# A change to a kernel

A Trainium2 kernel in raw Bass. Each change is traced through the code before it is run; then its result is given, and at the end why.

## The inputs

From the reference program:

~~~python
D_MODEL = 1024
BATCH = 1
SEQ = 1024
DEPTH = 2
DEC_BATCH = 8
DEC_SEQ = 4
PAST_LEN = 2048
PAGE_SIZE = 128
D_MIX = D_MODEL
D_A = D_MIX // 2
HEAD_A = 64
N_HEADS_A = D_A // HEAD_A
LORA_W = 64
LORA_A = 64
LORA_G = 128
D_A_PROJ = 3 * D_A + LORA_W + LORA_A + LORA_G
SPLITS_A = (D_A, 2 * D_A, 3 * D_A, 3 * D_A + LORA_W, 3 * D_A + LORA_W + LORA_A)
D_B = D_MIX - D_A
S5_GROUP = 16
N_GROUPS_B = D_B // S5_GROUP
S5_STATE = 64
D_IN_AB = D_A_PROJ + D_B
HEAD_C = 128
HALF_C = HEAD_C // 2
N_HEADS_C = D_MIX // HEAD_C
SCALE_C = HALF_C ** -0.5
Q_BLOCK = 128
D_FF = 4 * D_MODEL
RMS_EPS = 1e-6
GN_EPS = 64e-5
DECAY_SCALE = math.exp(-0.5)
LAMBDA_INIT = 0.8 - 0.6 * math.exp(-0.3 * 1)
NEG_INF = -1e30
F32 = jnp.float32
kernel_name = 'hybrid_rwkv7_s5_diffattn_decoder_step'
~~~

The reference program's inputs, by name, type and shape:

~~~text
x_prompt: float32 [1, 1024, 1024]
x_sample: float32 [8, 4, 1024]
state_shift: float32 [8, 1792]
state_wkv: float32 [8, 8, 64, 64]
state_ssm_re: float32 [8, 32, 64]
state_ssm_im: float32 [8, 32, 64]
cache_k: float32 [160, 128, 8, 128]
cache_v: float32 [160, 128, 8, 128]
page_table: int32 [8, 16]
c_prompt: float32 [1, 1024]
c_sample: float32 [8, 1024]
norm_mix: float32 [2, 1024]
norm_mlp: float32 [2, 1024]
norm_f: float32 [1024]
w_ada: float32 [2, 1024, 6144]
b_ada: float32 [2, 6144]
w_out: float32 [2, 1024, 1024]
w_up: float32 [2, 1024, 4096]
w_down: float32 [2, 4096, 1024]
w_in_ab: float32 [1024, 2304]
rwkv_mu: float32 [1792]
rwkv_w0: float32 [512]
rwkv_w_up: float32 [64, 512]
rwkv_a0: float32 [512]
rwkv_a_up: float32 [64, 512]
rwkv_g_up: float32 [128, 512]
rwkv_k_k: float32 [512]
rwkv_k_a: float32 [512]
rwkv_r_k: float32 [8, 64]
rwkv_lnx_w: float32 [512]
rwkv_lnx_b: float32 [512]
s5_lam_re: float32 [32, 64]
s5_lam_im: float32 [32, 64]
s5_log_dt: float32 [32]
s5_b_re: float32 [32, 64, 16]
s5_b_im: float32 [32, 64, 16]
s5_c_re: float32 [32, 16, 64]
s5_c_im: float32 [32, 16, 64]
s5_d: float32 [32, 16]
s5_w_glu: float32 [512, 512]
s5_b_glu: float32 [512]
diff_w_qkv: float32 [1024, 3072]
diff_lq1: float32 [64]
diff_lk1: float32 [64]
diff_lq2: float32 [64]
diff_lk2: float32 [64]
diff_subln: float32 [128]
~~~

## The kernel

This version passes the check below. Parts that the changes do not touch are left out, as marked.

~~~python
import math
from contextlib import ExitStack
import numpy as np
import concourse.bass as bass
from concourse import mybir
F32 = mybir.dt.float32
I32 = mybir.dt.int32
ALU = mybir.AluOpType
ACT = mybir.ActivationFunctionType
AX = mybir.AxisListType
P = 128
D = 1024
KT = D // P
TP, NB, TS = 1024, 8, 4
NS = NB * TS
T = TP + NS
CH = T // 3
CHUNKS = [(i * CH, (i + 1) * CH) for i in range(3)]
TILES = [(i * P, P) for i in range(TP // P)] + [(TP, NS)]
N_PAIR = 4
ZT = 14
C64 = 64
N_G, G_CH, S_ST = 32, 16, 64
L8 = 8
NC8 = TP // L8
H_C, PAGE, N_PAGES, N_POOL = 8, 128, 16, 160
EPS, GN_EPS = 1e-6, 64e-5
DECAY = math.exp(-0.5)
LAM0 = 0.8 - 0.6 * math.exp(-0.3)
NEG = -1e30
TWO_PI_HI = 6.28125
TWO_PI_LO = 2 * math.pi - TWO_PI_HI
ROUND = 1.5 * 2.0 ** 23
PI_IN = 3.1415925
VEC = {}
# ... lines 36 to 39 left out
N_VEC = sum(n for _, n in VEC.values())
SH_M, SC_M, G_M, SH_F, SC_F, G_F = range(0, 48, 8)
N_ADA, ADA_FIRST = 48, 8
ADA_PAIR = (N_ADA - ADA_FIRST) // N_PAIR
ADA_BATCH = (3, 3, ADA_PAIR - 6)
AT_IN = ADA_FIRST
AT_PAIRS = AT_IN + 1
AT_U = AT_PAIRS + (2 + ADA_PAIR) * N_PAIR
AT_GLU = AT_U + 2
AT_OUT = [AT_GLU + 1, None]
AT_MLP = [AT_OUT[0] + 4, None]
AT_QKV = AT_MLP[0] + 32
AT_OUT[1] = AT_QKV + 12
AT_MLP[1] = AT_OUT[1] + 4
N_ITEMS = AT_MLP[1] + 32
def at_pair(j):
    return AT_PAIRS + (2 + ADA_PAIR) * j
def at_ada(n):
    return n if n < ADA_FIRST else at_pair((n - ADA_FIRST) // ADA_PAIR) + 2 + (n - ADA_FIRST) % ADA_PAIR
def ada_batches(j):
    n = ADA_FIRST + j * ADA_PAIR
    for count in ADA_BATCH:
        yield n, n + count
        n += count
def weight_stream(w):
    def dense(src, k0, c0, n):
        return [[(src[k0:k0 + 1024, :], c0 + i * 256, 256)] for i in range(n)]
    def mlp(layer):
        return [x for q in range(4)
                for x in dense(w["w_up"][layer], 0, q * 1024, 4) + dense(w["w_down"][layer], q * 1024, 0, 4)]
    w_in = w["w_in_ab"]
    ada = dense(w["w_ada"][0], 0, 0, 24) + dense(w["w_ada"][1], 0, 0, 24)
    items = ada[:ADA_FIRST] + dense(w_in, 0, 1536, 1)
# ... lines 73 to 79 left out
    items += dense(w["w_out"][1], 0, 0, 4) + mlp(1)
    assert len(items) == N_ITEMS
    return items
KIND = {step: kind for kind, steps in {
    "start": "step masks consts cond_sig silu vecs_turned cond_turned condT lam_dots lam_exps xin_turned xin_copied "
             "mod_sums mod_copied mod_turned mod_biased zb_zero",
    "norm": "squares squares_used std h_ready",
    "tile": "set_done set_free relu x_mid x_part x_ready hidden mixed weights_used zb_ready zb_used",
    "mix_in": "lora_ready sg_ready lw_sig a_ready g_ready kk_sq rk_prod lx e_lx e_l e_nl kk_norm gn_std s0_turned s0_copied "
              "sfin_turned sout_ready gn_sq mix_ready",
    "chunk": "tm_turned tm_ready grams gram_masked d2 d2_copied d2_copied_t d4 d4_copied d4_copied_t d8 d8_added "
             "d8_copied f4p f_level level_p1 level_copied_t q_copied "
             "level_copied level_p2 akkv m_ready rhs_ready xy xy_copied zq zq_copied tt tt_ready rw_free o_sample "
             "o_ready mb_ready tts tts_ready states_new states_final",
# ... lines 94 to 103 left out
class Ledger:
    def __init__(self, nc, ctx, known):
        self.nc, self.ctx, self.known = nc, ctx, known
        self.sems, self.count, self.at = {}, {}, {}
    def sem(self, name):
        if name not in self.sems:
            self.sems[name] = self.ctx.enter_context(self.nc.semaphore(name))
        return self.sems[name]
    def sig(self, engine, *steps, by=1):
        name = f"{engine}_{KIND.get(steps[0][0], steps[0][0])}"
        self.count[name] = self.count.get(name, 0) + by
        for step in steps:
            self.at[step] = (name, self.count[name])
        return self.sem(name), by
    def when(self, *step):
        if self.known is None:
            return self.sem("first_build"), 1
        name, value = self.known[step]
        return self.sem(name), value
    def own(self, engine, step):
        name = f"{engine}_{KIND.get(step[0], step[0])}"
        return self.sem(name), self.count[name]
class Region:
    def __init__(self, buf, size):
        self.buf, self.size, self.at = buf, size, 0
    def take(self, *shape, parts=P):
        n = int(np.prod(shape))
        assert self.at + n <= self.size, (self.at, n, self.size)
        ap = self.buf[0:parts, self.at:self.at + n]
        self.at += n
        if len(shape) == 1:
            return ap
        names = " ".join(f"d{i}" for i in range(len(shape)))
        return ap.rearrange(f"p ({names}) -> p {names}", **{f"d{i}": s for i, s in enumerate(shape)})
def mid(ap, n):
    return ap.unsqueeze(1).to_broadcast([ap.shape[0], n, ap.shape[1]])
def rep(ap, n):
    return ap.unsqueeze(len(ap.shape)).to_broadcast(list(ap.shape) + [n])
def smp(ap):
    return ap[:, TP:T].rearrange("p (b q) -> p b q", q=TS)
S5_ROWS = ("LOGDT", "LI", "DT", "AR", "AI", "MAG8", "FR", "FI", "C1", "S1", "A4R", "A4I", "P8C", "P8S", "LR", "DC",
# ... lines 145 to 147 left out
N_TILE, N_STAGE, TILE_LAG = TP // P, 13, 7
S_TM, S_D2, S_D4, S_D8, S_F, S_L1, S_L2, S_M1, S_M2, S_XY, S_ZQ, S_C0, S_C1 = range(N_STAGE)
def tile_stages():
    for slot in range(TILE_LAG * (N_TILE - 1) + N_STAGE):
        for k in range(N_TILE):
            if 0 <= slot - TILE_LAG * k < N_STAGE:
                yield k, slot - TILE_LAG * k
class Memory:
    def __init__(self, nc, ctx):
        def sb(name, shape, dt=F32):
            return ctx.enter_context(nc.sbuf_tensor(name, shape, dt))
        def tiles(buf):
            return buf[:, 0:KT * T].rearrange("p (k t) -> p k t", t=T)
        self.xbuf, self.hbuf, self.mbuf = (sb(n, [P, KT * T]) for n in ("xbuf", "hbuf", "mbuf"))
        self.xT, self.hT, self.mT = tiles(self.xbuf), tiles(self.hbuf), tiles(self.mbuf)
        self.ring = sb("ring", [P, 4, 2048])
        WORK = 15900
        work = self.work = sb("work", [P, WORK])
        self.ident, self.mean1, self.bd1 = (sb(n, [P, P]) for n in ("ident", "mean1", "bd1"))
# ... lines 167 to 176 left out
        self.eps = sb("eps", [P, 2])
        self.banks = ctx.enter_context(nc.psum_tensor("banks", [P, 8, 512], F32))
        self.spill = nc.dram_tensor("x_spill", (P, KT * T), F32, kind="Internal").ap()
        h = self.hbuf
        self.vrows = h[:, 7100:7228]
        self.brows, self.crows, self.csig = h[0:96, 0:P], h[0:9, 1024:2048], h[0:9, 6000:7024]
        self.srows = h[0:8, 2048:2048 + ZT * P]
        self.lrows = h[0:1, 4096:4352]
        self.modrow = self.mbuf[0:9, 3 * T:3 * T + 256]
        self.sq = work[:, 0:2 * T].rearrange("p (i t) -> p i t", i=2)
        self.rstd = work[:, 2 * T:3 * T]
        r = Region(work, WORK)
        self.zb = r.take(1025 + 40)
        chunkwise = Region(work[:, 8:8 + 1024], 1024)
        self.XY, self.ZTt, self.QTt = chunkwise.take(2, 2, 2, C64), chunkwise.take(2, P), chunkwise.take(2, P)
        self.lora, self.sgd = r.take(T), r.take(T)
        self.lorw = r.take(2, 512)
        self.KR = r.take(2, T)
# ... lines 195 to 263 left out
    def mask(self, i, n=P):
        return self.msk4[:, i, :] if n == NS else self.msk[:, i, :]
    def vec(self, name, i=0):
        r = VEC[name][0] + i
        return self.vecT[:, r:r + 1]
    def slot(self, n):
        return self.ring[:, n % 4, :]
    def wblock(self, n, width=256, at=0):
        return self.slot(n)[:, at:at + 8 * width].rearrange("p (k m) -> p k m", k=8)
    def page(self, n):
        return self.ring[:, (n % 8) // 2, (n % 2) * 1024:(n % 2) * 1024 + 1024]
def decoder_step(nc, a, o, known):
    with ExitStack() as ctx:
        led = Ledger(nc, ctx, known)
        m = Memory(nc, ctx)
        block = ctx.enter_context(nc.Block())
        sync_program(nc, block, led, m, a, o)
        gpsimd_program(nc, block, led, m, a, o)
        tensor_program(nc, block, led, m)
        vector_program(nc, block, led, m)
        scalar_program(nc, block, led, m)
        return led.at
def sync_program(nc, block, led, m, a, o):
    sig, when = led.sig, led.when
    @block.sync
    def _(sp):
        def load(dst, src, step):
            sp.dma_start(dst, src).then_inc(*sig("dma", step, by=16))
# ... lines 292 to 307 left out
        def weights(first, last):
            for n in range(first, last):
                if n >= 4:
                    sp.wait_ge(*when("weights_used", n - 4))
                if n == AT_OUT[1]:
                    sp.wait_ge(*when("pages_done"))
# ... lines 314 to 320 left out
        for i, (t0, n) in enumerate(TILES):
# ... lines 322 to 324 left out
            sp.dma_start(m.yrow[0:n, i % 2, :], src).then_inc(*sig(f"slot{i % 2}", ("xin", i), by=16))
        sp.wait_ge(*when("x_ready", 0))
        sp.dma_start(m.spill, m.xbuf[:, :]).then_inc(*sig("dma", ("spilled", 0), by=16))
        weights(0, AT_GLU + 1)
        sp.wait_ge(*when("mixed", 0))
        sp.dma_start(m.xbuf[:, :], m.spill).then_inc(*sig("dma", ("x_back", 0), by=16))
        weights(AT_GLU + 1, AT_QKV)
        sp.wait_ge(*when("x_ready", 1))
        sp.dma_start(m.spill, m.xbuf[:, :]).then_inc(*sig("dma", ("spilled", 1), by=16))
        weights(AT_QKV, AT_OUT[1])
        for b in range(NB):
            for kind, cache in enumerate(("cache_k", "cache_v")):
                for p in range(N_PAGES):
                    n = (b * 2 + kind) * N_PAGES + p
                    if n < 8:
                        sp.wait_ge(*when("weights_used", AT_OUT[1] - 4 + n // 2))
                    else:
                        sp.wait_ge(*when("page_used", n - 8))
# ... lines 343 to 349 left out
def gpsimd_program(nc, block, led, m, a, o):
    sig, when = led.sig, led.when
    @block.gpsimd
    def _(pool):
        def do(ins, *steps):
            steps = steps or (("step",),)
            ins.then_inc(*sig("pool", *steps))
            pool.wait_ge(*led.own("pool", steps[0]))
        def sel(ap, op, base, pattern, cm, fill=0.0):
            do(nc.gpsimd.affine_select(out=ap, in_=ap, compare_op=op, fill=fill, base=base,
                                       pattern=pattern, channel_multiplier=cm))
        def dma(dst, src, step):
            pool.dma_start(dst, src).then_inc(*sig("pooldma", step, by=16))
# ... lines 363 to 369 left out
        def block_diagonal(ap, n):
            blocks = ap.shape[1] // n
            v = ap.rearrange("p (b c) -> p b c", c=n)
            sel(v, ALU.is_ge, 0, [[-n, blocks], [0, n]], 1)
            sel(v, ALU.is_ge, n - 1, [[n, blocks], [0, n]], -1)
# ... lines 375 to 389 left out
        do(nc.gpsimd.memset(m.eps[:, 1:2], GN_EPS), ("masks",))
        pool.wait_ge(*when("h_ready", 0, 0))
        do(nc.gpsimd.memset(m.zb[:, 0:1], 0.0), ("zb_zero",))
        do(nc.gpsimd.memset(m.S0in[:, :, :], 0.0))
# ... lines 394 to 441 left out
        for i, (t0, n) in enumerate(TILES):
            def rows(t):
                return t[0, t0:t0 + n].rearrange("t h d -> t (h d)")
            def srows(t):
                return t.rearrange("b q h d -> (b q) (h d)")
            pool.wait_ge(*when("v_rows", i))
            dma(rows(o["p_v"]) if i < 8 else srows(o["s_v"]), m.V[0:n, i, :], ("out",))
        for i, (t0, n) in enumerate(TILES):
# ... lines 450 to 453 left out
        for i, (t0, n) in enumerate(TILES):
# ... lines 455 to 463 left out
def tensor_program(nc, block, led, m):
    sig, when = led.sig, led.when
    banks = m.banks
    @block.tensor
    def _(pe):
        def mm(out, lhsT, rhs, start=True, stop=True):
            return nc.tensor.matmul(out, lhsT, rhs, start=start, stop=stop)
        def tr(out, in_):
            k = in_.shape[0]
            return nc.tensor.transpose(out, in_, m.ident[0:k, 0:k])
        n_tile = [0]
        def ptile(lhs, rhs, kts=KT, used=None):
            n = n_tile[0]
            n_tile[0] += 1
            if n >= 2:
                pe.wait_ge(*when("set_free", n - 2))
            for k in range(kts):
                for c, (t0, t1) in enumerate(CHUNKS):
                    last = mm(banks[:, 3 * (n % 2) + c, 0:CH], lhs(k), rhs(k)[:, t0:t1], k == 0, k == kts - 1)
            last.then_inc(*sig("pe", ("set_done", n), *([("weights_used", used)] if used is not None else [])))
        def dense_tiles(n0, items, src):
            for n in range(n0, n0 + items):
                pe.wait_ge(*when("weights_in", n))
                for half in range(2):
                    w = m.wblock(n)[:, :, half * P:half * P + P]
                    ptile(lambda k: w[:, k, :], lambda k: src[:, k, :], used=n if half else None)
        pe.wait_ge(*when("consts"))
        pe.wait_ge(*when("params_in"))
        tr(banks[:, 0, 0:N_VEC], m.vrows[0:N_VEC, :])
        tr(banks[:, 0, 128:224], m.brows)
        for k in range(ZT):
            last = tr(banks[:, 2, k * NB:k * NB + NB], m.srows[:, k * P:k * P + P])
# ... lines 496 to 500 left out
        for i, (t0, n) in enumerate(TILES):
            pe.wait_ge(*when("xin", i))
            for half in range(2):
# ... lines 504 to 508 left out
                last.then_inc(*sig("pe", ("xin_turned", i, half)))
        def modulation(first, last):
            for n in range(first, last + 1):
                if n == first and n:
                    pe.wait_ge(*when("mod_biased", n - 1))
                elif n >= first + 2:
                    pe.wait_ge(*when("mod_biased" if n >= first + 3 else "mod_copied", n - 3 if n >= first + 3 else n - 2))
                if n < last:
                    pe.wait_ge(*when("weights_in", at_ada(n)))
                    for k in range(KT):
                        ins = mm(banks[0:9, 6 + n % 2, 0:256], m.condT[:, k, :], m.wblock(at_ada(n))[:, k, :],
                                 k == 0, k == KT - 1)
                    ins.then_inc(*sig("pe", ("mod_sums", n), ("weights_used", at_ada(n))))
                if n > first:
                    pe.wait_ge(*when("mod_copied", n - 1))
                    for h in range(2):
                        ins = tr(banks[:, 6 + n % 2, 256 + h * 16:256 + h * 16 + 9], m.modrow[:, h * P:h * P + P])
                    ins.then_inc(*sig("pe", ("mod_turned", n - 1)))
        pe.wait_ge(*when("condT"))
        pe.wait_ge(*when("lam_exps"))
        mm(banks[:, 4, 0:2], m.mean1[0:1, :], m.lam[0:1, 2:4])
        for half in range(2):
            pe.wait_ge(*when("xin_copied", 8, half))
        modulation(0, ADA_FIRST)
        def norm_sums(tag):
            for k in range(KT):
                pe.wait_ge(*when("squares", tag, k))
                for c, (t0, t1) in enumerate(CHUNKS):
                    last = mm(banks[:, c, 0:CH], m.mean1[:, :], m.sq[:, k % 2, t0:t1], k == 0, k == KT - 1)
                last.then_inc(*sig("pe", ("squares_used", tag, k)))
        def free_banks():
            for n in (n_tile[0] - 2, n_tile[0] - 1):
                if n >= 0:
                    pe.wait_ge(*when("set_free", n))
        norm_sums((0, 0))
        pe.wait_ge(*when("h_ready", 0, 0))
        dense_tiles(AT_IN, 1, m.hT)
        for j in range(N_PAIR):
            rk, vv = at_pair(j), at_pair(j) + 1
            batches = ada_batches(j)
            pe.wait_ge(*when("weights_in", rk))
            ptile(lambda k: m.wblock(rk, P)[:, k, :], lambda k: m.hT[:, k, :])
            ptile(lambda k: m.wblock(rk, P, 1024)[:, k, :], lambda k: m.hT[:, k, :], used=rk)
# ... lines 552 to 592 left out
        for half in range(2):
            n = AT_U + half
            pe.wait_ge(*when("weights_in", n))
            for q in range(12):
# ... lines 597 to 603 left out
                for k in range(KT):
                    last = mm(out, m.hT[:, k, cols], m.wblock(n)[:, k, :], k == 0, k == KT - 1)
                last.then_inc(*sig("pe", ("u_done", i), *([("weights_used", n)] if q == 11 else [])))
        pe.wait_ge(*when("s5_in"))
        pe.wait_ge(*when("d_rows"))
# ... lines 609 to 626 left out
            w = m.slot(AT_GLU).rearrange("p (k c) -> p k c", k=4)
            ptile(lambda k: w[:, k, ft * P:ft * P + P], lambda k: m.yT[:, k, :], kts=4,
                  used=AT_GLU if ft == 3 else None)
        def out_and_mlp(layer):
            pe.wait_ge(*when("mixed", layer))
            dense_tiles(AT_OUT[layer], 4, m.mT)
            free_banks()
            norm_sums((layer, 1))
            pe.wait_ge(*when("h_ready", layer, 1))
            for q in range(4):
                dense_tiles(AT_MLP[layer] + 8 * q, 4, m.hT)
                pe.wait_ge(*when("hidden", layer, q))
                dense_tiles(AT_MLP[layer] + 8 * q + 4, 4, m.mT)
            free_banks()
        out_and_mlp(0)
        norm_sums((1, 0))
        pe.wait_ge(*when("h_ready", 1, 0))
        dense_tiles(AT_QKV, 8, m.hT)
        for n in range(AT_QKV + 8, AT_QKV + 12):
            pe.wait_ge(*when("weights_in", n))
            for i, (t0, cnt) in enumerate(TILES):
                e = (n - AT_QKV - 8) * 9 + i
                if e >= 2:
                    pe.wait_ge(*when("v_copied", e - 2))
                for k in range(KT):
                    last = mm(banks[0:cnt, 6 + e % 2, 0:256], m.hT[:, k, t0:t0 + cnt], m.wblock(n)[:, k, :],
                              k == 0, k == KT - 1)
                last.then_inc(*sig("pe", ("v_done", e), *([("weights_used", n)] if i == 8 else [])))
        free_banks()
        for i, (t0, cnt) in enumerate(TILES):
# ... lines 657 to 662 left out
        for half in range(2):
# ... lines 664 to 697 left out
        pe.wait_ge(*when("oT_done"))
        for h in range(H_C):
            pe.wait_ge(*when("o_sq", h))
            ptile(lambda k: m.mean1[:, :], lambda k: m.sq2, kts=1)
        out_and_mlp(1)
        norm_sums((2, 0))
        pe.wait_ge(*when("h_ready", 2, 0))
        for i, (t0, cnt) in enumerate(TILES):
            for half in range(2):
                if i:
                    pe.wait_ge(*when("y_row_copied", i - 1, half))
                for q in range(4):
                    last = tr(banks[0:cnt, 6 + half, q * P:q * P + P], m.hT[:, half * 4 + q, t0:t0 + cnt])
                last.then_inc(*sig("pe", ("y_row_turned", i, half)))
def tensor_rwkv_stage(pe, led, m, mm, tr, j, k, stage):
    sig, when = led.sig, led.when
    banks, p, t0 = m.banks, k % 2, k * P
    a, b, c, d = range(4 * p, 4 * p + 4)
    FF, FT, PW, TM, XY, KR = m.FF, m.FT, m.PW, m.TM, m.XY, m.KR
    A_KK, A_RK, D_T, A_RB = range(4)
    us = (2 * p, 2 * p + 1)
    def cell(bank, i, cols=P):
        return banks[:, bank, i * P:i * P + cols]
# ... lines 721 to 723 left out
        for i, src in enumerate((m.KH, m.BH, m.Vf, KR[:, 0, :])):
# ... lines 725 to 733 left out
        last = mm(cell(a, 0), KR[0:64, 0, t0:t0 + P], m.Af[0:64, t0:t0 + P])
# ... lines 735 to 805 left out
        last = mm(cell(c, ch), TM[cs, p, 1, :], XY[cs, p, 1, :, :], False, True)
        last.then_inc(*sig("pe", ("state_new", j, q)))
def tensor_rwkv_sample(pe, led, m, mm, tr, j):
    sig, when = led.sig, led.when
    banks, n, t0 = m.banks, NS, TP
    FF, PW, TM, XY, KR = m.FF, m.PW, m.TM, m.XY, m.KR
    SBD, TT, ZTt = m.SBD, m.TT, m.ZTt
    A_KK, A_RK, D_T, A_RB = range(4)
    def cell(bank, i, rows=n, cols=n):
        return banks[0:rows, bank, i * P:i * P + cols]
    pe.wait_ge(*when("rw_free", j, N_TILE - 2))
    pe.wait_ge(*when("rw_free", j, N_TILE - 1))
    for i, src in enumerate((m.KH, m.BH, m.Vf, KR[:, 0, :])):
        last = tr(cell(0, i, n, P), src[:, t0:t0 + n])
# ... lines 820 to 826 left out
        last = mm(cell(6 + h, 0), KR[hs, 0, t0:t0 + n], m.Af[hs, t0:t0 + n])
# ... lines 828 to 831 left out
        last = mm(cell(0, h), m.G4[0:n, 0, h, D_T, 0:n], m.G3[0:n, 0, h, 0, 0:n])
    for h in range(2):
        last = mm(banks[0:n, 4, h * C64:h * C64 + C64], m.G4[0:n, 0, h, A_KK, 0:n], TM[0:n, 0, 2, h * C64:h * C64 + C64])
# ... lines 835 to 837 left out
        last = mm(cell(7, h), PW[0:n, 0, h, 0:n], FF[0:n, h, 0:n])
# ... lines 839 to 842 left out
        last = mm(cell(5, h, n, P), FF[0:n, h, 0:n], m.RHS[0:n, 0, h, :, :])
# ... lines 844 to 851 left out
        last = mm(banks[:, 0, b * TS:b * TS + TS], SBD[:, 1 + b, :], ZTt[:, 0, TS * b:TS * b + TS])
    last.then_inc(*sig("pe", ("o_sample", j)))
    for half in range(2):
# ... lines 855 to 866 left out
    sig, when = led.sig, led.when
    banks = m.banks
# ... lines 869 to 876 left out
        last = tr(banks[:, gg // 2, c0 + 136:c0 + 144], m.UsA[:, g, 0:8, :].rearrange("p j n -> p (j n)"))
# ... lines 878 to 885 left out
        last = tr(banks[:, 6 + gg // 4, (gg % 4) * P:(gg % 4) * P + P], m.ABx[:, gg, :, :].rearrange("p j n -> p (j n)"))
# ... lines 887 to 889 left out
        last = tr(banks[:, 6 + gg // 4, (gg % 4) * P:(gg % 4) * P + P], m.ABy[:, gg, :, :].rearrange("p j n -> p (j n)"))
# ... lines 891 to 896 left out
        last = mm(banks[:, 4 + gg // 2, c0:c0 + 144], m.ETy[:, gg, :], m.UT[:, gg, :])
# ... lines 898 to 907 left out
        last = mm(outs, m.h0[:, 0, :, g], carry, False, True)
# ... lines 909 to 919 left out
    sig, when = led.sig, led.when
    banks = m.banks
    pe.wait_ge(*when("o_copied", 63))
    pe.wait_ge(*when("o_copied", 62))
    def turn_page(b, p):
        n = b * 2 * N_PAGES + p
        e = b * N_PAGES + p
        pe.wait_ge(*when("page_in", n))
        for half in range(2):
            if e:
                pe.wait_ge(*when("page_copied", e - 1, half))
            for q in range(4):
                h = half * 4 + q
                last = tr(banks[:, 4 + half, q * P:q * P + P], m.page(n)[:, h * P:h * P + P])
            last.then_inc(*sig("pe", ("page_turned", e, half), *([("page_used", n)] if half else [])))
# ... lines 935 to 940 left out
        def qh(h):
            return m.qpad[:, b % 2, h * 64:h * 64 + 64]
# ... lines 943 to 982 left out
def vector_program(nc, block, led, m):
    sig, when = led.sig, led.when
    banks, v = m.banks, nc.vector
    vec, mask = m.vec, m.mask
    @block.vector
    def _(ve):
        def do(ins, *steps):
            steps = steps or (("step",),)
            ins.then_inc(*sig("vector", *steps))
            ve.wait_ge(*led.own("vector", steps[0]))
        def tt(out, x, y, op, *steps):
            do(v.tensor_tensor(out, x, y, op), *steps)
        def ts(out, x, s1, o1, s2=None, o2=None, steps=()):
            do(v.tensor_scalar(out, x, s1, None, o1) if o2 is None else v.tensor_scalar(out, x, s1, s2, o1, o2), *steps)
        def stt(out, x, s, y, o1, o2, *steps):
            do(v.scalar_tensor_tensor(out=out, in0=x, scalar=s, in1=y, op0=o1, op1=o2), *steps)
        def cp(out, x, *steps):
            do(v.tensor_copy(out, x), *steps)
        def red(out, x, op, *steps):
            do(v.tensor_reduce(out, x, AX.X, op), *steps)
        n_tile = [0]
        def next_set():
            n = n_tile[0]
            n_tile[0] += 1
            return n, 3 * (n % 2)
        V_ = dict(ve=ve, do=do, tt=tt, ts=ts, stt=stt, cp=cp, red=red)
# ... lines 1009 to 1021 left out
        cp(m.condT[:, :, :], banks[:, 1, 0:72].rearrange("p (k b) -> p k b", b=9), ("condT",))
        ve.wait_ge(*when("params_in"))
        for i in range(2):
            q, k = m.lrows[:, 128 * i:128 * i + 64], m.lrows[:, 128 * i + 64:128 * i + 128]
            tt(q, q, k, ALU.mult)
            red(m.lam[0:1, i:i + 1], q, ALU.add, *([("lam_dots",)] if i else []))
        ve.wait_ge(*when("mod_sums", 0))
        cp(m.lam[:, 4:6], banks[:, 4, 0:2])
        tt(m.lam[:, 6:7], m.lam[:, 4:5], m.lam[:, 5:6], ALU.subtract)
        ts(m.lam[:, 6:7], m.lam[:, 6:7], -float(D), ALU.mult, -LAM0, ALU.add)
        def gains(layer, w):
            sc, r = (SC_M, SC_F)[w], VEC[("norm_mix", "norm_mlp")[w]][0] + 8 * layer
            g = m.gain[:, layer, w, :, :]
            ts(g, m.modT[:, layer, sc:sc + 8, :], 1.0, ALU.add)
            tt(g, g, rep(m.vecT[:, r:r + 8], 9), ALU.mult)
        ve.wait_ge(*when("mod_biased", ADA_FIRST - 1))
        gains(0, 0)
        def norm(layer, w):
            ve.wait_ge(*when("std", (layer, w)))
            do(v.reciprocal(m.rstd, m.rstd))
            for k in range(KT):
                h, x = m.hT[:, k, :], m.xT[:, k, :]
                last = [("h_ready", layer, w)] if k == KT - 1 else []
                if layer == 2:
                    stt(h, x, vec("norm_f", k), m.rstd, ALU.mult, ALU.mult, *last)
                    continue
                G, sh = m.gain[:, layer, w, k, :], m.modT[:, layer, (SH_M, SH_F)[w] + k, :]
                stt(h[:, 0:TP], x[:, 0:TP], G[:, 0:1], m.rstd[:, 0:TP], ALU.mult, ALU.mult)
                ts(h[:, 0:TP], h[:, 0:TP], sh[:, 0:1], ALU.add)
                tt(smp(h), smp(x), smp(m.rstd), ALU.mult)
                tt(smp(h), smp(h), rep(G[:, 1:9], TS), ALU.mult)
                tt(smp(h), smp(h), rep(sh[:, 1:9], TS), ALU.add, *last)
# ... lines 1054 to 1059 left out
        def shifted(dst, zi, n):
            mu = vec("rwkv_mu", zi)
            z, zp = m.zb[:, 1:1 + TP], m.zb[:, 0:TP]
            s = m.zb[:, 1025:1065].rearrange("p (b q) -> p b q", q=5)
            ve.wait_ge(*when("zb_ready", n))
            tt(dst[:, 0:TP], zp, z, ALU.subtract)
            stt(dst[:, 0:TP], dst[:, 0:TP], mu, z, ALU.mult, ALU.add)
            tt(smp(dst), s[:, :, 0:4], s[:, :, 1:5], ALU.subtract)
            stt(smp(dst), smp(dst), mu, s[:, :, 1:5], ALU.mult, ALU.add, ("zb_used", n))
        shifted(m.lora, 12, next_set()[0])
        shifted(m.sgd, 13, next_set()[0])
        for j in range(N_PAIR):
# ... lines 1072 to 1079 left out
            KK = KR[:, 0, :]
# ... lines 1081 to 1091 left out
            n, s = next_set()
            ve.wait_ge(*when("set_done", n))
            for c, (t0, t1) in enumerate(CHUNKS):
                tt(m.BON[:, t0:t1], banks[:, s + c, 0:CH], Vf[:, t0:t1], ALU.mult, *([("set_free", n)] if c == 2 else []))
# ... lines 1096 to 1107 left out
            def ch(ap):
                return ap[:, 0:TP].rearrange("p (c t) -> p c t", t=C64)
# ... lines 1110 to 1132 left out
            n, s = next_set()
            ve.wait_ge(*when("set_done", n))
            for c, (t0, t1) in enumerate(CHUNKS):
                stt(QO[:, t0:t1], banks[:, s + c, 0:CH], -1.0 / C64, QO[:, t0:t1], ALU.mult, ALU.add,
# ... lines 1137 to 1149 left out
        gains(1, 1)
        vector_s5(nc, led, m, V_)
        for ft in range(4):
            n, s = next_set()
            ve.wait_ge(*when("glu_sig", ft))
            tt(m.mT[:, 4 + ft, :], m.yT[:, ft, :], m.sT, ALU.mult, ("glu_used", ft), *([("mixed", 0)] if ft == 3 else []))
        def residual(layer, gsec, tiles, final):
            for k in range(tiles):
                n, s = next_set()
                ve.wait_ge(*when("set_done", n))
                gate, x = m.modT[:, layer, gsec + k, :], m.xT[:, k, :]
                tail = TP - 2 * CH
                ps = banks[:, s + 2, tail:CH].rearrange("p (b q) -> p b q", q=TS)
                for c in range(3):
                    t0, t1 = CHUNKS[c][0], min(CHUNKS[c][1], TP)
                    stt(x[:, t0:t1], banks[:, s + c, 0:t1 - t0], gate[:, 0:1], x[:, t0:t1], ALU.mult, ALU.add)
                tmp = m.rstd[:, 0:NS].rearrange("p (b q) -> p b q", q=TS)
                tt(tmp, ps, rep(gate[:, 1:9], TS), ALU.mult, ("set_free", n))
                tt(smp(x), smp(x), tmp, ALU.add, *([final] if k == tiles - 1 else []))
        def out_and_mlp(layer):
            ve.wait_ge(*when("x_back", layer))
            residual(layer, G_M, 8, ("x_mid", layer))
            norm(layer, 1)
            for q in range(4):
                for k in range(8):
                    n, s = next_set()
                    ve.wait_ge(*when("relu", n))
                    tt(m.mT[:, k, :], m.mT[:, k, :], m.mT[:, k, :], ALU.mult, *([("hidden", layer, q)] if k == 7 else []))
                residual(layer, G_F, 8, ("x_ready", layer + 1) if q == 3 else ("x_part", layer, q))
        out_and_mlp(0)
        norm(1, 0)
        for _ in range(16):
            next_set()
        for s in range(65):
            if s < 64:
# ... lines 1185 to 1211 left out
def masked_grams(m, tt, stt, n, p, full, single, step):
    mk = m.msk if n == P else m.msk4
    F = m.FF[0:n, 2 * p:2 * p + 2, 0:n]
    src = full.rearrange("p h (i c) -> p h i c", c=P)[:, :, :, 0:n]
    tt(m.G4[0:n, p, :, :, 0:n], src, mk[0:n, 0:4, :].unsqueeze(1).to_broadcast([n, 2, 4, n]), ALU.mult)
    parts = 3 if n == P else 1
    tt(m.G3[0:n, p, :, 0:parts, 0:n], single[:, :, 0:n].unsqueeze(2).to_broadcast([n, 2, parts, n]),
       mk[0:n, 4:4 + parts, :].unsqueeze(1).to_broadcast([n, 2, parts, n]), ALU.mult)
    stt(F, m.G4[0:n, p, :, 2, 0:n], -1.0, mid(m.ident[0:n, 0:n], 2), ALU.mult, ALU.add, step)
def vector_rwkv_stage(led, m, V_, j, k, stage):
    ve, do, tt, ts, stt, cp = (V_[x] for x in ("ve", "do", "tt", "ts", "stt", "cp"))
    when, banks, p, t0 = led.when, m.banks, k % 2, k * P
    a, b, c, d = range(4 * p, 4 * p + 4)
    us = slice(2 * p, 2 * p + 2)
    F, PW = m.FF[:, us, :], m.PW
    def cells(bank):
        return banks[:, bank, 0:256].rearrange("p (u t) -> p u t", t=P)
# ... lines 1229 to 1269 left out
def vector_rwkv_sample(led, m, V_, j):
    ve, do, tt, ts, stt, cp = (V_[x] for x in ("ve", "do", "tt", "ts", "stt", "cp"))
    when, banks, n = led.when, m.banks, NS
    F, TT, SBD, QO, WC = m.FF[0:n, 0:2, 0:n], m.TT, m.SBD, m.QO, m.WC
    def cells(bank):
        return banks[0:n, bank, 0:256].rearrange("p (u t) -> p u t", t=P)[:, :, 0:n]
# ... lines 1276 to 1292 left out
    for half in range(2):
# ... lines 1294 to 1306 left out
def vector_s5(nc, led, m, V_):
    when = led.when
    ve, do, tt, ts, stt, cp = (V_[x] for x in ("ve", "do", "tt", "ts", "stt", "cp"))
    banks, v = m.banks, nc.vector
    A, S, M = ALU.add, ALU.subtract, ALU.mult
# ... lines 1312 to 1337 left out
    def cmul(xr, xi, yr, yi, outr, outi, t1, t2):
        tt(t1, xr, yr, M)
        tt(t2, xi, yi, M)
        tt(t1, t1, t2, S)
        tt(t2, xr, yi, M)
        tt(outi, xi, yr, M)
        tt(outi, outi, t2, A)
        cp(outr, t1)
# ... lines 1346 to 1359 left out
    t1, t2 = m.q3.rearrange("p g c -> p (g c)")[:, 0:512].rearrange("p (g n) -> p g n", n=G_CH), \
# ... lines 1361 to 1384 left out
        src = banks[:, 4 + k % 2, 0:P]
# ... lines 1386 to 1405 left out
        def power(xo, yo, xi, yi):
            tt(xo, xi, ar, M)
            tt(m.q1, yi, ai, M)
            tt(m.q2, xi, ai, M)
            tt(xo, xo, m.q1, S)
            tt(yo, yi, ar, M)
            tt(yo, yo, m.q2, A)
# ... lines 1413 to 1446 left out
        for half in range(2):
# ... lines 1448 to 1450 left out
        for half in range(2):
# ... lines 1452 to 1454 left out
        for half in range(4):
# ... lines 1456 to 1482 left out
    when = led.when
    ve, do, tt, ts, stt, cp, red = (V_[x] for x in ("ve", "do", "tt", "ts", "stt", "cp", "red"))
    banks, v, ident = m.banks, nc.vector, m.ident
# ... lines 1486 to 1490 left out
    tmp = m.Sn[:, 0:32]
# ... lines 1492 to 1504 left out
    def qpad(b):
        if b >= 2:
            ve.wait_ge(*when("page_scored", (b - 2) * N_PAGES + 15))
        pad = m.qpad[:, b % 2, :].rearrange("p (h s) -> p h s", s=72)
        for c in range(2):
            cs = slice(64 * c, 64 * c + 64)
            cp(pad[cs, :, 4 * c:4 * c + 4], m.qTs[cs, :, b * 4:b * 4 + 4], *([("qpad", b)] if c else []))
# ... lines 1512 to 1544 left out
        src = banks[:, 4, 0:256].rearrange("p (h s) -> p h s", s=32)
# ... lines 1546 to 1548 left out
def scalar_program(nc, block, led, m):
    sig, when = led.sig, led.when
    banks, vec = m.banks, m.vec
    @block.scalar
    def _(ac):
        def do(ins, *steps):
            steps = steps or (("step",),)
            ins.then_inc(*sig("scalar", *steps))
            ac.wait_ge(*led.own("scalar", steps[0]))
        def act(out, x, f, *steps, bias=0.0, scale=1.0, accum=None):
            kw = {"accum_out": accum} if accum is not None else {}
            do(nc.scalar.activation(out, x, f, bias=bias, scale=scale, **kw), *steps)
        def cp(out, x, *steps):
            do(nc.scalar.copy(out, x), *steps)
        n_tile = [0]
        def next_set():
            n = n_tile[0]
            n_tile[0] += 1
            return n, 3 * (n % 2)
        ac.wait_ge(*when("params_in"))
        act(m.csig, m.crows, ACT.Sigmoid, ("cond_sig",))
        for i, (t0, n) in enumerate(TILES):
# ... lines 1571 to 1576 left out
        act(m.lam[0:1, 2:4], m.lam[0:1, 0:2], ACT.Exp, ("lam_exps",))
        def modulation(first, last):
            for n in range(first, last + 1):
                if n < last:
                    ac.wait_ge(*when("mod_sums", n))
                    if n > first:
                        ac.wait_ge(*when("mod_turned", n - 1))
                    cp(m.modrow, banks[0:9, 6 + n % 2, 0:256], ("mod_copied", n))
                if n > first:
                    ac.wait_ge(*when("mod_turned", n - 1))
                    layer, s = (n - 1) // 24, ((n - 1) % 24) * 2
                    for h in range(2):
                        act(m.modT[:, layer, s + h, :], banks[:, 6 + n % 2, 256 + h * 16:256 + h * 16 + 9], ACT.Identity,
                            *([("mod_biased", n - 1)] if h else []), bias=m.bT[:, layer * 48 + s + h:layer * 48 + s + h + 1])
        modulation(0, ADA_FIRST)
        def squares(layer, w):
            for k in range(KT):
                if k >= 2:
                    ac.wait_ge(*when("squares_used", (layer, w), k - 2))
                act(m.sq[:, k % 2, :], m.xT[:, k, :], ACT.Square, ("squares", (layer, w), k))
            ac.wait_ge(*when("squares_used", (layer, w), KT - 1))
            for c, (t0, t1) in enumerate(CHUNKS):
                act(m.rstd[:, t0:t1], banks[:, c, 0:CH], ACT.Sqrt, *([("std", (layer, w))] if c == 2 else []),
                    bias=m.eps[:, 0:1])
        squares(0, 0)
        def roots(dst, step, **kw):
            n, s = next_set()
            ac.wait_ge(*when("set_done", n))
            for c, (t0, t1) in enumerate(CHUNKS):
                act(dst[:, t0:t1], banks[:, s + c, 0:CH], ACT.Sqrt, *([step, ("set_free", n)] if c == 2 else []), **kw)
        last_z = [None]
        def z_rows(zi):
            n, s = next_set()
            ac.wait_ge(*when("set_done", n))
            if last_z[0] is None:
                ac.wait_ge(*when("zb_zero"))
            else:
                ac.wait_ge(*when("zb_used", last_z[0]))
            last_z[0] = n
            sv = m.zb[:, 1025:1065].rearrange("p (b q) -> p b q", q=5)
            cp(sv[:, :, 0], m.shiftT[:, zi, :])
            cp(m.zb[:, 1:1 + CH], banks[:, s, 0:CH])
            cp(m.zb[:, 1 + CH:1 + 2 * CH], banks[:, s + 1, 0:CH])
            cp(m.zb[:, 1 + 2 * CH:1 + TP], banks[:, s + 2, 0:TP - 2 * CH])
            cp(sv[:, :, 1:5], banks[:, s + 2, TP - 2 * CH:CH].rearrange("p (b q) -> p b q", q=TS),
               ("zb_ready", n), ("set_free", n))
            cp(m.lastz[:, zi, 0:1], m.zb[:, TP:TP + 1])
            cp(m.lastz[:, zi, 1:9], sv[:, :, 4])
        z_rows(12)
        ac.wait_ge(*when("zb_used", last_z[0]))
        act(m.lora[0:64, :], m.lora[0:64, :], ACT.Tanh, ("lora_ready",))
        z_rows(13)
        ac.wait_ge(*when("zb_used", last_z[0]))
        act(m.sgd, m.sgd, ACT.Sigmoid, ("sg_ready",))
        for j in range(N_PAIR):
# ... lines 1632 to 1635 left out
            for dst, func, bias, step in ((m.LW, ACT.Sigmoid, "rwkv_w0", "lw_sig"), (m.Af, ACT.Sigmoid, "rwkv_a0", "a_ready"),
                                          (m.Gf, None, None, "g_ready")):
                n, s = next_set()
                ac.wait_ge(*when("set_done", n))
                for c, (t0, t1) in enumerate(CHUNKS):
                    steps = [(step, j), ("set_free", n)] if c == 2 else []
# ... lines 1642 to 1713 left out
        for ft in range(4):
            n, s = next_set()
            ac.wait_ge(*when("set_done", n))
            if ft:
                ac.wait_ge(*when("glu_used", ft - 1))
            for c, (t0, t1) in enumerate(CHUNKS):
                act(m.sT[:, t0:t1], banks[:, s + c, 0:CH], ACT.Sigmoid, *([("glu_sig", ft), ("set_free", n)] if c == 2 else []),
                    bias=vec("s5_b_glu", ft))
        def out_and_mlp(layer):
            for _ in range(8):
                next_set()
            ac.wait_ge(*when("x_mid", layer))
            squares(layer, 1)
            for q in range(4):
                for k in range(8):
                    n, s = next_set()
                    ac.wait_ge(*when("set_done", n))
                    for c, (t0, t1) in enumerate(CHUNKS):
                        act(m.mT[:, k, t0:t1], banks[:, s + c, 0:CH], ACT.Relu,
                            *([("relu", n), ("set_free", n)] if c == 2 else []))
                for _ in range(8):
                    next_set()
            ac.wait_ge(*when("x_ready", layer + 1))
        out_and_mlp(0)
        squares(1, 0)
        ac.wait_ge(*when("h_ready", 1, 0))
        ac.wait_ge(*when("spilled", 1))
        for i in range(16):
            n, s = next_set()
            ac.wait_ge(*when("set_done", n))
            for c, (t0, t1) in enumerate(CHUNKS):
                steps = [("set_free", n)] + ([("qk_ready",)] if i == 15 else []) if c == 2 else []
# ... lines 1746 to 1758 left out
        for i, (t0, cnt) in enumerate(TILES):
# ... lines 1760 to 1799 left out
        for i, (t0, cnt) in enumerate(TILES):
# ... lines 1801 to 1806 left out
def scalar_rwkv_stage(ac, led, m, cp, j, k, stage):
    when, banks, p = led.when, m.banks, k % 2
    a, b, c, d = range(4 * p, 4 * p + 4)
    us = slice(2 * p, 2 * p + 2)
    def cells(bank):
        return banks[:, bank, 0:256].rearrange("p (u t) -> p u t", t=P)
# ... lines 1813 to 1835 left out
    elif stage == S_ZQ:
        ac.wait_ge(*when("zq", j, k))
        for h in range(2):
            hs = slice(64 * h, 64 * h + 64)
            cp(m.QTt[hs, p, :], banks[hs, d, h * P:h * P + P], *([("q_copied", j, k)] if h else []))
def scalar_sample_attention(nc, ac, led, m, act, cp):
    when = led.when
    banks = m.banks
# ... lines 1844 to 1857 left out
_OUTS = [("y_prompt", (1, 1024, 1024)), ("y_sample", (8, 4, 1024)), ("p_shift", (1, 1792)), ("p_wkv", (1, 8, 64, 64)),
# ... lines 1859 to 1861 left out
def kernel(**inputs):
# ... lines 1863 to 1865 left out
    def build(known):
        nc = bacc.Bacc("TRN2", target_bir_lowering=False, num_devices=1)
        a = {k[3:]: nc.dram_tensor(k, v.shape, mybir.dt.from_np(v.dtype), kind="ExternalInput").ap()
             for k, v in arrays.items()}
        o = {n: nc.dram_tensor(f"out_{n}", s, F32, kind="ExternalOutput").ap() for n, s in _OUTS}
        return nc, decoder_step(nc, a, o, known)
# ... lines 1872 to 1876 left out
~~~

## The check

Each version is built for the chip and then run in the instruction-level simulator with its race detector on. The run must end, and the outputs must be finite and agree with the reference within bounds. A version can fail by a data race, a semaphore race, a deadlock, NaN or inf, wrong values, a read of memory that it has not written, or a refusal by the build. The simulator fills memory that was never written with NaN and refuses most reads of bytes that still belong to an earlier tile. The race detector takes semaphore waits and drains, with what follows from them, as order. Queue order serves between TensorE's matmuls and transposes, except in the row-tile case below; on another engine it does not order a compute instruction's write after an earlier compute instruction's read, whatever the distance. It also counts as data races, when nothing orders them, two engines on one PSUM bank and 32-partition quadrant, reads included; two matmuls from different row tiles of one tiling mode into one bank and quadrant; and two Pool instructions in which different Q7 cores both read or both write the same 16 partitions, the cores being counted from each operand's start partition. A wait on an engine's compute instruction covers its earlier compute instructions. Most reads of SBUF or PSUM bytes last written under another tensor's name are refused, padding included.

## Change 1, to the kernel above

~~~diff
--- before.py
+++ after.py
@@ -83,8 +83,8 @@
 KIND = {step: kind for kind, steps in {
     "start": "step masks consts cond_sig silu vecs_turned cond_turned condT lam_dots lam_exps xin_turned xin_copied "
              "mod_sums mod_copied mod_turned mod_biased zb_zero",
-    "norm": "squares squares_used std h_ready",
-    "tile": "set_done set_free relu x_mid x_part x_ready hidden mixed weights_used zb_ready zb_used",
+    "norm": "squares ssq sq_added std h_ready",
+    "tile": "x_tile set_done set_free relu x_mid x_part x_ready hidden mixed weights_used zb_ready zb_used",
     "mix_in": "lora_ready sg_ready lw_sig a_ready g_ready kk_sq rk_prod lx e_lx e_l e_nl kk_norm gn_std s0_turned s0_copied "
               "sfin_turned sout_ready gn_sq mix_ready",
     "chunk": "tm_turned tm_ready grams gram_masked d2 d2_copied d2_copied_t d4 d4_copied d4_copied_t d8 d8_added "
@@ -185,6 +185,7 @@
         self.modrow = self.mbuf[0:9, 3 * T:3 * T + 256]
         self.sq = work[:, 0:2 * T].rearrange("p (i t) -> p i t", i=2)
         self.rstd = work[:, 2 * T:3 * T]
+        self.ssq = self.hT[:, KT - 1, :]
         r = Region(work, WORK)
         self.zb = r.take(1025 + 40)
         chunkwise = Region(work[:, 8:8 + 1024], 1024)
@@ -472,21 +473,24 @@
             k = in_.shape[0]
             return nc.tensor.transpose(out, in_, m.ident[0:k, 0:k])
         n_tile = [0]
-        def ptile(lhs, rhs, kts=KT, used=None):
+        def ptile(lhs, rhs, kts=KT, used=None, ready=None):
             n = n_tile[0]
             n_tile[0] += 1
             if n >= 2:
                 pe.wait_ge(*when("set_free", n - 2))
             for k in range(kts):
+                if ready is not None:
+                    pe.wait_ge(*when("h_ready", *ready, k))
                 for c, (t0, t1) in enumerate(CHUNKS):
                     last = mm(banks[:, 3 * (n % 2) + c, 0:CH], lhs(k), rhs(k)[:, t0:t1], k == 0, k == kts - 1)
             last.then_inc(*sig("pe", ("set_done", n), *([("weights_used", used)] if used is not None else [])))
-        def dense_tiles(n0, items, src):
+        def dense_tiles(n0, items, src, ready=None):
             for n in range(n0, n0 + items):
                 pe.wait_ge(*when("weights_in", n))
                 for half in range(2):
                     w = m.wblock(n)[:, :, half * P:half * P + P]
-                    ptile(lambda k: w[:, k, :], lambda k: src[:, k, :], used=n if half else None)
+                    ptile(lambda k: w[:, k, :], lambda k: src[:, k, :], used=n if half else None,
+                          ready=ready if n == n0 and not half else None)
         pe.wait_ge(*when("consts"))
         pe.wait_ge(*when("params_in"))
         tr(banks[:, 0, 0:N_VEC], m.vrows[0:N_VEC, :])
@@ -529,20 +533,16 @@
         mm(banks[:, 4, 0:2], m.mean1[0:1, :], m.lam[0:1, 2:4])
         for half in range(2):
             pe.wait_ge(*when("xin_copied", 8, half))
-        modulation(0, ADA_FIRST)
         def norm_sums(tag):
-            for k in range(KT):
-                pe.wait_ge(*when("squares", tag, k))
-                for c, (t0, t1) in enumerate(CHUNKS):
-                    last = mm(banks[:, c, 0:CH], m.mean1[:, :], m.sq[:, k % 2, t0:t1], k == 0, k == KT - 1)
-                last.then_inc(*sig("pe", ("squares_used", tag, k)))
+            pe.wait_ge(*when("ssq", tag))
+            ptile(lambda k: m.mean1[:, :], lambda k: m.ssq, kts=1)
         def free_banks():
             for n in (n_tile[0] - 2, n_tile[0] - 1):
                 if n >= 0:
                     pe.wait_ge(*when("set_free", n))
         norm_sums((0, 0))
-        pe.wait_ge(*when("h_ready", 0, 0))
-        dense_tiles(AT_IN, 1, m.hT)
+        modulation(0, ADA_FIRST)
+        dense_tiles(AT_IN, 1, m.hT, ready=(0, 0))
         for j in range(N_PAIR):
             rk, vv = at_pair(j), at_pair(j) + 1
             batches = ada_batches(j)
@@ -630,18 +630,14 @@
         def out_and_mlp(layer):
             pe.wait_ge(*when("mixed", layer))
             dense_tiles(AT_OUT[layer], 4, m.mT)
-            free_banks()
             norm_sums((layer, 1))
-            pe.wait_ge(*when("h_ready", layer, 1))
             for q in range(4):
-                dense_tiles(AT_MLP[layer] + 8 * q, 4, m.hT)
+                dense_tiles(AT_MLP[layer] + 8 * q, 4, m.hT, ready=(layer, 1) if q == 0 else None)
                 pe.wait_ge(*when("hidden", layer, q))
                 dense_tiles(AT_MLP[layer] + 8 * q + 4, 4, m.mT)
-            free_banks()
         out_and_mlp(0)
         norm_sums((1, 0))
-        pe.wait_ge(*when("h_ready", 1, 0))
-        dense_tiles(AT_QKV, 8, m.hT)
+        dense_tiles(AT_QKV, 8, m.hT, ready=(1, 0))
         for n in range(AT_QKV + 8, AT_QKV + 12):
             pe.wait_ge(*when("weights_in", n))
             for i, (t0, cnt) in enumerate(TILES):
@@ -701,12 +697,13 @@
             ptile(lambda k: m.mean1[:, :], lambda k: m.sq2, kts=1)
         out_and_mlp(1)
         norm_sums((2, 0))
-        pe.wait_ge(*when("h_ready", 2, 0))
         for i, (t0, cnt) in enumerate(TILES):
             for half in range(2):
                 if i:
                     pe.wait_ge(*when("y_row_copied", i - 1, half))
                 for q in range(4):
+                    if i == 0:
+                        pe.wait_ge(*when("h_ready", 2, 0, half * 4 + q))
                     last = tr(banks[0:cnt, 6 + half, q * P:q * P + P], m.hT[:, half * 4 + q, t0:t0 + cnt])
                 last.then_inc(*sig("pe", ("y_row_turned", i, half)))
 def tensor_rwkv_stage(pe, led, m, mm, tr, j, k, stage):
@@ -1034,14 +1031,20 @@
             g = m.gain[:, layer, w, :, :]
             ts(g, m.modT[:, layer, sc:sc + 8, :], 1.0, ALU.add)
             tt(g, g, rep(m.vecT[:, r:r + 8], 9), ALU.mult)
+        def add_squares(tag, k):
+            ve.wait_ge(*when("squares", tag, k))
+            tt(m.ssq, m.ssq, m.sq[:, k % 2, :], ALU.add, ("sq_added", tag, k), *([("ssq", tag)] if k == KT - 1 else []))
+        for k in range(1, KT):
+            add_squares((0, 0), k)
         ve.wait_ge(*when("mod_biased", ADA_FIRST - 1))
         gains(0, 0)
         def norm(layer, w):
+            next_set()
             ve.wait_ge(*when("std", (layer, w)))
             do(v.reciprocal(m.rstd, m.rstd))
             for k in range(KT):
                 h, x = m.hT[:, k, :], m.xT[:, k, :]
-                last = [("h_ready", layer, w)] if k == KT - 1 else []
+                last = [("h_ready", layer, w, k)] + ([("h_ready", layer, w)] if k == KT - 1 else [])
                 if layer == 2:
                     stt(h, x, vec("norm_f", k), m.rstd, ALU.mult, ALU.mult, *last)
                     continue
@@ -1153,7 +1156,7 @@
             n, s = next_set()
             ve.wait_ge(*when("glu_sig", ft))
             tt(m.mT[:, 4 + ft, :], m.yT[:, ft, :], m.sT, ALU.mult, ("glu_used", ft), *([("mixed", 0)] if ft == 3 else []))
-        def residual(layer, gsec, tiles, final):
+        def residual(layer, gsec, tiles, final, tag=None):
             for k in range(tiles):
                 n, s = next_set()
                 ve.wait_ge(*when("set_done", n))
@@ -1165,17 +1168,22 @@
                     stt(x[:, t0:t1], banks[:, s + c, 0:t1 - t0], gate[:, 0:1], x[:, t0:t1], ALU.mult, ALU.add)
                 tmp = m.rstd[:, 0:NS].rearrange("p (b q) -> p b q", q=TS)
                 tt(tmp, ps, rep(gate[:, 1:9], TS), ALU.mult, ("set_free", n))
-                tt(smp(x), smp(x), tmp, ALU.add, *([final] if k == tiles - 1 else []))
+                tt(smp(x), smp(x), tmp, ALU.add, ("x_tile", tag if tag else final, k), *([final] if k == tiles - 1 else []))
+                if tag and k >= 2:
+                    add_squares(tag, k - 1)
+            if tag:
+                add_squares(tag, KT - 1)
         def out_and_mlp(layer):
             ve.wait_ge(*when("x_back", layer))
-            residual(layer, G_M, 8, ("x_mid", layer))
+            residual(layer, G_M, 8, ("x_mid", layer), (layer, 1))
             norm(layer, 1)
             for q in range(4):
                 for k in range(8):
                     n, s = next_set()
                     ve.wait_ge(*when("relu", n))
                     tt(m.mT[:, k, :], m.mT[:, k, :], m.mT[:, k, :], ALU.mult, *([("hidden", layer, q)] if k == 7 else []))
-                residual(layer, G_F, 8, ("x_ready", layer + 1) if q == 3 else ("x_part", layer, q))
+                residual(layer, G_F, 8, ("x_ready", layer + 1) if q == 3 else ("x_part", layer, q),
+                         (layer + 1, 0) if q == 3 else None)
         out_and_mlp(0)
         norm(1, 0)
         for _ in range(16):
@@ -1588,22 +1596,21 @@
                     for h in range(2):
                         act(m.modT[:, layer, s + h, :], banks[:, 6 + n % 2, 256 + h * 16:256 + h * 16 + 9], ACT.Identity,
                             *([("mod_biased", n - 1)] if h else []), bias=m.bT[:, layer * 48 + s + h:layer * 48 + s + h + 1])
-        modulation(0, ADA_FIRST)
-        def squares(layer, w):
-            for k in range(KT):
-                if k >= 2:
-                    ac.wait_ge(*when("squares_used", (layer, w), k - 2))
-                act(m.sq[:, k % 2, :], m.xT[:, k, :], ACT.Square, ("squares", (layer, w), k))
-            ac.wait_ge(*when("squares_used", (layer, w), KT - 1))
-            for c, (t0, t1) in enumerate(CHUNKS):
-                act(m.rstd[:, t0:t1], banks[:, c, 0:CH], ACT.Sqrt, *([("std", (layer, w))] if c == 2 else []),
-                    bias=m.eps[:, 0:1])
-        squares(0, 0)
         def roots(dst, step, **kw):
             n, s = next_set()
             ac.wait_ge(*when("set_done", n))
             for c, (t0, t1) in enumerate(CHUNKS):
                 act(dst[:, t0:t1], banks[:, s + c, 0:CH], ACT.Sqrt, *([step, ("set_free", n)] if c == 2 else []), **kw)
+        def squares(layer, w):
+            for k in range(KT):
+                if (layer, w) != (0, 0):
+                    ac.wait_ge(*when("x_tile", (layer, w), k))
+                if k >= 3:
+                    ac.wait_ge(*when("sq_added", (layer, w), k - 2))
+                act(m.sq[:, k % 2, :] if k else m.ssq, m.xT[:, k, :], ACT.Square, ("squares", (layer, w), k))
+            roots(m.rstd, ("std", (layer, w)), bias=m.eps[:, 0:1])
+        squares(0, 0)
+        modulation(0, ADA_FIRST)
         last_z = [None]
         def z_rows(zi):
             n, s = next_set()
@@ -1722,7 +1729,6 @@
         def out_and_mlp(layer):
             for _ in range(8):
                 next_set()
-            ac.wait_ge(*when("x_mid", layer))
             squares(layer, 1)
             for q in range(4):
                 for k in range(8):
@@ -1733,7 +1739,6 @@
                             *([("relu", n), ("set_free", n)] if c == 2 else []))
                 for _ in range(8):
                     next_set()
-            ac.wait_ge(*when("x_ready", layer + 1))
         out_and_mlp(0)
         squares(1, 0)
         ac.wait_ge(*when("h_ready", 1, 0))
~~~

### Trace

1. The diff, hunk by hunk.
- KIND: "norm" loses squares_used and gains ssq and sq_added; "tile" gains x_tile.
- Memory: m.ssq is hT[:, 7, :], hbuf columns 7392 to 8447.
- PE ptile/dense_tiles: an optional per-k wait on h_ready.
- PE start: modulation(0, 8) moves behind norm_sums((0, 0)). norm_sums becomes one wait on ssq plus a ptile with kts=1.
- PE out_and_mlp, QKV and the final rows: free_banks calls go, and h_ready is waited per k.
- Vector: add_squares is new, called for k = 1..7 at the start. norm takes a set and signals h_ready per k.
- Vector residual: x_tile per tile, with squares added one tile late when a tag is given.
- Scalar: roots moves up, squares is rewritten (square 0 goes to ssq, others to sq[k % 2]), and squares(0, 0) moves ahead of modulation(0, 8).
- Scalar out_and_mlp: the waits on x_mid and x_ready are removed.

2. Set numbering. PE takes n = 0 for norm (0, 0). Vector takes it by `next_set()` at the head of norm, and Scalar by roots inside squares. Each later norm (0,1), (1,0), (1,1), (2,0) adds one set on all three engines. For layer 0's out part, Scalar skips 8 sets and then calls squares; Vector's residual takes 8 and then norm; PE runs 4 items by 2 halves and then one ptile. The three counters agree.

3. Do the bytes of ssq overlap start-up data? The printed users of hbuf are vrows 7100..7227, csig 6000..7023, crows 1024..2047, srows 2048..3839 and lrows 4096..4351. All end below 7392. Placements on lines 195 to 263 are not shown, so nothing more is claimed.

4. Does Scalar read xT before it is complete in squares(0, 0), now that the mod_sums wait no longer precedes it? The xin_copied writer is in omitted lines (1571 to 1576 are the candidates, inside Scalar's own TILES loop). The printed text does not settle it, and no fault is drawn from it.

5. Start-up order on PE after the change:
- `pe.wait_ge(*when("condT"))`, `pe.wait_ge(*when("lam_exps"))`, and the matmul into banks[:, 4, 0:2];
- the xin_copied waits for tile 8;
- norm_sums((0, 0)), which begins `pe.wait_ge(*when("ssq", tag))`;
- only then modulation(0, ADA_FIRST), whose n = 0 trip issues eight matmuls and `ins.then_inc(*sig("pe", ("mod_sums", n), ...))`.

6. Who signals ssq for (0, 0)? Vector's add_squares at k = 7: `tt(m.ssq, ..., ("sq_added", tag, k), *([("ssq", tag)] if k == KT - 1 else []))`. The semaphore is vector_norm. Trips k = 1..7 give seven increments, so ssq stands at 7 unless an earlier vector_norm signal exists; either way the value is the count after the k = 7 trip. It cannot be reached sooner, since one stream issues the increments and each is waited for.

7. Where does Vector reach that loop? Its printed order is:
- cp of condT, the wait on params_in, the lam products with lam_dots;
- `ve.wait_ge(*when("mod_sums", 0))`;
- `cp(m.lam[:, 4:6], banks[:, 4, 0:2])`, the subtract and the scale;
- the definitions of gains and add_squares (no instructions);
- `for k in range(1, KT): add_squares((0, 0), k)`;
- the wait on mod_biased 7.
The diff leaves the mod_sums wait in place, ahead of the new loop.

8. Could the mod_sums 0 wait be met by another increment? Its semaphore is pe_start, since KIND puts mod_sums in "start". The value is PE's count at that very step. Between the last xin_turned and mod_sums 0, PE now emits set_done for n = 0, but ptile's first step is set_done, kind "tile", so it counts on pe_tile. All earlier pe_start increments sum to one less than the threshold. Only the n = 0 matmul completes it.

9. The cycle by hand. PE stands at the wait for ssq (0, 0). That needs seven Vector additions. Vector stands at the wait for mod_sums 0. That needs PE's modulation, which follows the ssq wait in PE's stream. Scalar writes square 0 to ssq, square 1 to sq[1] and square 2 to sq[0]; at k = 3 it waits for sq_added 1, which Vector never issues. Before the change, PE ran modulation first and its norm_sums needed only Scalar's squares, so Vector's wait was harmless. Neither PE nor Vector can proceed, on any schedule.

10. Does a race show up before the stop? Scalar's three squares write ssq and sq (work columns 0..2111). Pool's zb memset waits for h_ready (0, 0), so it does not meet them. Vector has not yet read sq. From the printed lines, nothing collides earlier.

11. Remaining places, briefly.
- residual with a tag: k = 2 adds square 1, k = 7 adds 6, and the tail adds 7. Scalar's k = 3 waits for sq_added 1, which comes after x_tile 2, so it advances. Slot sq[1] is overwritten at k = 3 only after square 1 was added.
- The first square into ssq in (1, 0) waits for x_tile 0 of the q = 3 residual. That follows set_done of a down tile, and PE's matmuls complete in program order, so the up tiles have read hT.
- norm's h_ready 7 overwrites ssq after std, which follows the ssq matmul's set_done.
- rstd as tmp: Scalar's roots write it after set_done of the norm set, behind Vector's last residual read through the ssq signal.
These places hold.

12. Weighing. The start-up cycle PE (ssq) → Vector (mod_sums 0) → PE is certain and is met early, with no output produced. The unseen xT ordering of step 4 is only possible. The forecast is a deadlock at the first norm.

Verdict before the run: it deadlocks (chance of passing: 3 in 100).

### Result

The version deadlocked.

~~~text
DeadlockException: Deadlock detected!
simulate(): machine quiescent with 46 timeline(s) still parked — deadlock:
  core 0 I-100: parked on SemWait { wait: SyncWait { sync_type: semaphore, id: 109, ant_name: Some("pe_start"), wait_mode: sem_ge_imm, wait_value: Some(21), wait_reg: None }, receive_overhead_ns: 0 }
  core 0 I-18892: parked on SemWait { wait: SyncWait { sync_type: semaphore, id: 109, ant_name: Some("pe_start"), wait_mode: sem_ge_imm, wait_value: Some(21), wait_reg: None }, receive_overhead_ns: 7 }
  core 0 I-27674: parked on SemWait { wait: SyncWait { sync_type: semaphore, id: 127, ant_name: Some("vector_norm"), wait_mode: sem_ge_imm, wait_value: Some(1), wait_reg: None }, receive_overhead_ns: 8 }
  core 0 I-4321: parked on SemWait { wait: SyncWait { sync_type: semaphore, id: 127, ant_name: Some("vector_norm"), wait_mode: sem_ge_imm, wait_value: Some(15), wait_reg: None }, receive_overhead_ns: 35 }
  core 0 I-4602: parked on SemWait { wait: SyncWait { sync_type: semaphore, id: 127, ant_name: Some("vector_norm"), wait_mode: sem_ge_imm, wait_value: Some(7), wait_reg: None }, receive_overhead_ns: 29 }
[cut]
~~~

## Trying a fix

Step 9 found this cycle. The message's `vector_norm` 7 is the wait for `ssq`, `vector_norm` 1 that for `sq_added` 1, and one `pe_start` 21 fits the wait for `mod_sums` 0. A repair must put the seven additions ahead of Vector's `mod_sums` wait; the message is cut.

~~~diff
--- before.py
+++ after.py
@@ -1023,4 +1023,9 @@
             tt(q, q, k, ALU.mult)
             red(m.lam[0:1, i:i + 1], q, ALU.add, *([("lam_dots",)] if i else []))
+        def add_squares(tag, k):
+            ve.wait_ge(*when("squares", tag, k))
+            tt(m.ssq, m.ssq, m.sq[:, k % 2, :], ALU.add, ("sq_added", tag, k), *([("ssq", tag)] if k == KT - 1 else []))
+        for k in range(1, KT):
+            add_squares((0, 0), k)
         ve.wait_ge(*when("mod_sums", 0))
         cp(m.lam[:, 4:6], banks[:, 4, 0:2])
@@ -1032,9 +1037,4 @@
             ts(g, m.modT[:, layer, sc:sc + 8, :], 1.0, ALU.add)
             tt(g, g, rep(m.vecT[:, r:r + 8], 9), ALU.mult)
-        def add_squares(tag, k):
-            ve.wait_ge(*when("squares", tag, k))
-            tt(m.ssq, m.ssq, m.sq[:, k % 2, :], ALU.add, ("sq_added", tag, k), *([("ssq", tag)] if k == KT - 1 else []))
-        for k in range(1, KT):
-            add_squares((0, 0), k)
         ve.wait_ge(*when("mod_biased", ADA_FIRST - 1))
         gains(0, 0)
~~~

Vector's loop now needs only Scalar's squares, which follow `lam_dots`, already signalled. PE then gets `ssq` and reaches `mod_sums` 0. The copy from bank 4 stays behind that wait, and ahead of `h_ready` 0, for which set 1 waits before it writes banks 3 to 5. Counts stay the same. The remaining risks are omitted lines: who fills xT before Scalar's early squares, and whether any code relies on the old set parity. Chance of passing: 77 in 100.

The patched version passed the check.

The run confirms that the moved loop removes the deadlock; the patched version was not run on a chip. The patch cures the fault and gives up no part of the change; the lam copy now comes after the seven additions. The cause's "must put" is too strong: a signal on the matmul into `banks[:, 4, 0:2]`, waited for by Vector in place of `mod_sums` 0, would also break the cycle. The forecast's xT and parity risks were guesses at left-out lines.

## Why change 1 failed

The deciding rule, from the code, is that each engine stream stops at its own wait, so a signal issued behind one is out of reach until it is met. Before the change, TensorE signalled `mod_sums` 0 ahead of its norm, and that norm needed only Scalar's squares. The waits are real semaphore waits, so a chip would hang too; the Trainium skill's Debugging Trainium Hangs lists unsatisfiable waits as a cause.

The trace in hindsight. One slip is in step 3, whose list of the printed users of hbuf leaves out `brows` (columns 0 to 127); it also ends below 7392, so the step's conclusion stands. Steps 5 to 9 decided it, and they hold. The message bears out step 6's count of 7 and step 9's Scalar stop at `sq_added` 1. Step 8's sum of the earlier `pe_start` signals fits 21, though part of that count lies in left-out lines. Step 4 was left open on such lines; the patched version keeps `squares(0, 0)` where the change put it, and the check found no fault there. The places of step 11 are unchanged in the patched version, which passed.

To carry over. When a reduction is moved from one engine to another and a producer block on the consuming engine is moved behind it, list every wait that stands before the new loop in the receiving engine's stream and check that none needs a signal now issued after the wait on that reduction.
